# A change to a kernel

A Trainium2 kernel in Tile. Each change is traced through the code before it is run; then its result is given, and at the end why.

## The inputs

From the reference program:

~~~python
D_MODEL = 1024
BATCH = 1
SEQ = 1024
DEPTH = 2
GRID_W = 64
CTX_LEN = 256
N_MIXERS = 2
N_Q_HEADS = 16
N_KV_HEADS = 4
HEAD_DIM = 128
ATTN_WIDTH = N_Q_HEADS * HEAD_DIM
KV_WIDTH = N_KV_HEADS * HEAD_DIM
ATTN_PROJ = 2 * ATTN_WIDTH + 2 * KV_WIDTH
WINDOW = 128
BLOCK = 128
ROPE_BASE = 10000.0
CONV_WIDTH = 2 * D_MODEL
CONV_PROJ = 3 * CONV_WIDTH
CONV_K = 31
EPS = 1e-6
kernel_name = "hybrid_swa_sink_conformer_prefix_dit"
_drawn_inputs = setup_inputs
def setup_inputs(seed: int = 0) -> dict:
    key = jax.random.key(seed)
    ks = jax.random.split(key, 20)
    n_attn = (DEPTH + N_MIXERS - 1) // N_MIXERS
    n_conv = DEPTH // N_MIXERS
    nrm = jax.random.normal
    f32 = jnp.float32
    return {
        "x": nrm(ks[0], (BATCH, SEQ, D_MODEL), f32),
        "c": nrm(ks[1], (BATCH, D_MODEL), f32),
        "ctx": nrm(ks[2], (BATCH, CTX_LEN, D_MODEL), f32),
        "c_ctx": nrm(ks[3], (D_MODEL,), f32),
        "ada_w": nrm(ks[4], (DEPTH, D_MODEL, 3 * D_MODEL), f32) * D_MODEL ** -0.5,
        "ada_b": nrm(ks[5], (DEPTH, 3 * D_MODEL), f32) * 0.01,
        "norm_g": 1.0 + 0.01 * nrm(ks[6], (DEPTH, D_MODEL), f32),
        "attn_w_in": nrm(ks[7], (n_attn, D_MODEL, ATTN_PROJ), f32) * D_MODEL ** -0.5,
        "attn_sink": nrm(ks[8], (n_attn, N_Q_HEADS), f32) * 0.5,
        "attn_w_out": nrm(ks[9], (n_attn, ATTN_WIDTH, D_MODEL), f32) * ATTN_WIDTH ** -0.5,
        "conv_w_in": nrm(ks[10], (n_conv, D_MODEL, CONV_PROJ), f32) * D_MODEL ** -0.5,
        "conv_b_in": nrm(ks[11], (n_conv, CONV_PROJ), f32) * 0.01,
        "conv_dw_w": nrm(ks[12], (n_conv, CONV_K, CONV_WIDTH), f32) * CONV_K ** -0.5,
        "conv_dw_b": nrm(ks[13], (n_conv, CONV_WIDTH), f32) * 0.01,
        "conv_ln_g": 1.0 + 0.01 * nrm(ks[14], (n_conv, CONV_WIDTH), f32),
        "conv_ln_b": nrm(ks[15], (n_conv, CONV_WIDTH), f32) * 0.01,
        "conv_w_out": nrm(ks[16], (n_conv, CONV_WIDTH, D_MODEL), f32) * CONV_WIDTH ** -0.5,
        "final_g": 1.0 + 0.01 * nrm(ks[17], (D_MODEL,), f32),
    }
def setup_inputs(seed=0):
    import zlib
    import numpy as np
    out = dict(_drawn_inputs(seed))
    spreads = {}
    factors = {'ada_b': 5.506,
     'norm_g': 8.0,
     'attn_sink': 8.0,
     'conv_b_in': 54.106,
     'conv_dw_b': 64.0,
     'conv_ln_g': 64.0,
     'conv_ln_b': 64.0,
     'final_g': 31.974}
    for name, (base, spread) in spreads.items():
        noise = np.random.default_rng([zlib.crc32(name.encode()), seed]).standard_normal(out[name].shape)
        drawn = base * np.exp(spread * noise) if base else spread * noise
        out[name] = __import__('jax').numpy.asarray(drawn.astype(out[name].dtype))
    for name, factor in factors.items():
        out[name] = (out[name] * factor).astype(out[name].dtype)
    return out
~~~

## The kernel

This version passes the check below. Parts that the changes do not touch are left out, as marked.

~~~python
from contextlib import ExitStack
from collections import deque
import numpy as np
import concourse.bass as bass
import concourse.tile as tile
from concourse import mybir
from concourse._compat import with_exitstack
F32 = mybir.dt.float32
F32R = mybir.dt.float32r
AF = mybir.ActivationFunctionType
ALU = mybir.AluOpType
P = 128
D = 1024
T = 1024
CT = 256
KT = D // P
NH = 16
NG = 4
HD = 128
AW = NH * HD
KW = NG * HD
CW = 2 * D
NJ = CW // P
TAPS = 31
EPS = 1e-6
SCALE = HD ** -0.5
NEG = -1.0e30
TB = T // P
ADA_FP = ((0, 0),)
FILL = 12
DEFER = 6
EARLY = 2
FIRST = 5
EARLY_ROWS = 7
EARLY_FROM = 3
KEEP = 8
BYBLOCK = 3
ZV = (1, 4, 7)
P_COST = 1.5
D_COST = 0.75
JSPLIT = 15
ZFROM = 8
EA = 2
LOWS = 5
LATE_FROM = 7
LN_AT = (1, 6, 7)
LN1_AT = ((0, 2), (1, 0), (1, 1))
class Pages:
    def __init__(self, pool, n, tag, words):
        self.pool, self.tag, self.words = pool, tag, words
        self.free_ = deque(range(n))
        self.at = {}
        self.count = 0
    def alloc(self, dt, shape=None, name="pg"):
        if not self.free_:
            raise RuntimeError(str([t[1].name for t in self.at.values()]))
        i = self.free_.popleft()
        self.count += 1
        t = self.pool.tile([P] + list(shape or [self.words]), dt, tag=f"{self.tag}{i}",
                           name=f"{name}_{self.tag}_{self.count}", bufs=1)
        self.at[id(t)] = (i, t)
        return t
    def free(self, *ts):
        for t in ts:
            i, _ = self.at.pop(id(t))
            self.free_.append(i)
class InOrder:
    def __init__(self, tc, eng):
        self.tc, self.eng, self.on = tc, eng, False
    def __getattr__(self, name):
        f = getattr(self.eng, name)
        def call(*a, **k):
            r = f(*a, **k)
            return self.tc.keep_in_program_order(r) if self.on else r
        return call
@with_exitstack
def backbone_kernel(
    ctx_stack: ExitStack,
    tc: tile.TileContext,
    x, c, ctx, c_ctx, ada_w, ada_b, norm_g, attn_w_in, attn_sink, attn_w_out,
    conv_w_in, conv_b_in, conv_dw_w, conv_dw_b, conv_ln_g, conv_ln_b, conv_w_out, final_g,
    k_cos, k_sin, k_mask, k_ident, k_sel,
    out,
):
    nc = tc.nc
    V, A, G, PE, SY = (InOrder(tc, e) for e in (nc.vector, nc.scalar, nc.gpsimd, nc.tensor, nc.sync))
    def pin(which):
        for k, e in zip("VAGPS", (V, A, G, PE, SY)):
            e.on = k in which
    PSUM = bass.MemoryType.PSUM
    cpool = ctx_stack.enter_context(tc.tile_pool(name="cpool", bufs=1))
    pgpool = ctx_stack.enter_context(tc.tile_pool(name="pages", bufs=1))
    ps = ctx_stack.enter_context(tc.tile_pool(name="ps", bufs=2, space=PSUM))
    dr = ctx_stack.enter_context(tc.tile_pool(name="dr", bufs=1, space=bass.MemoryType.DRAM))
    pg = Pages(pgpool, 45, "page", 1024)
    hp = Pages(pgpool, 6, "half", 528)
    uid = [0]
    def nm(s):
        uid[0] += 1
        return f"{s}_{uid[0]}"
    def ps_s():
        return ps.tile([P, 1024], F32, tag="s", name=nm("pss"), bufs=2)
    oflip = [0]
    def ps_o(i=None):
        if i is None:
            oflip[0] ^= 1
            i = oflip[0]
        return ps.tile([P, 512], F32, tag=f"o{i}", name=nm("pso"), bufs=1)
    def ps_g():
        return ps.tile([P, 512], F32, tag="g", name=nm("psg"), bufs=2)
    flip = [0]
    def ps_og():
        flip[0] ^= 1
        return ps_o() if flip[0] else ps_g()
    def ctile(shape, dt, name):
        return cpool.tile(shape, dt, tag=name, name=name, bufs=1)
    def small(shape, dt=F32, name="sm", bufs=2):
        return cpool.tile(shape, dt, tag=f"{name}", name=nm(name), bufs=bufs)
    def act(out, in_, func, **kw):
        return A.activation(out=out, in_=in_, func=func, **kw)
    def tt(eng, out, a, b, op):
        return eng.tensor_tensor(out=out, in0=a, in1=b, op=op)
    def stt(out, in0, scalar, in1, op0, op1):
        return V.scalar_tensor_tensor(out=out, in0=in0, scalar=scalar, in1=in1, op0=op0, op1=op1)
    def split_lo(eng, lo, full, hi):
        return tt(eng, lo, full, hi.bitcast(F32), ALU.subtract)
    ident = ctile([P, P], F32, "ident")
    vt = ctile([P, P], F32, "vt")
    sel = ctile([P, 2], F32, "sel")
    sink = ctile([P, NH], F32, "sink")
    nsink = ctile([P, NH], F32, "nsink")
    ones = ctile([P, P], F32, "ones")
    dww = ctile([P, NJ, TAPS], F32, "dww")
# ... lines 134 to 142 left out
    def rstd_of(ssum, n, width):
        ms = small([P, width], name=f"ms{width}")
        V.tensor_scalar(out=ms, in0=ssum, scalar1=1.0 / n, scalar2=EPS, op0=ALU.mult, op1=ALU.add)
        sq = small([P, width], name=f"sq{width}")
        act(sq, ms, AF.Sqrt)
        r = small([P, width], name=f"rr{width}")
        V.reciprocal(r, sq)
        q = small([P, width], name=f"rq{width}")
        tt(V, q, r, r, ALU.mult)
        tt(V, q, q, ms, ALU.mult)
        V.tensor_scalar(out=q, in0=q, scalar1=-0.5, scalar2=1.5, op0=ALU.mult, op1=ALU.add)
        r2 = small([P, width], name=f"r2{width}")
        tt(V, r2, r, q, ALU.mult)
        return r2
    def mm3(o, wh, wl, rh, rl, start, stop):
        PE.matmul(o, wh, rh, start=start, stop=False)
        PE.matmul(o, wh, rl, start=False, stop=False)
        PE.matmul(o, wl, rh, start=False, stop=stop)
    class WStream:
        def __init__(self, srcs, nraw=2, lo_eng=None, hp=False):
            self.hp = hp
            self.srcs = srcs
            self.raw, self.hl = {}, {}
            self.nl = self.ns = 0
            self.nraw = nraw
            self.lo_eng = lo_eng or (lambda i: V)
        def load(self):
            if self.nl >= len(self.srcs) or self.nl - self.ns >= self.nraw:
                return
            i = self.nl
            r = pg.alloc(F32, [KT, P], "wraw")
            SY.dma_start(out=r, in_=self.srcs[i].rearrange("(k p) n -> p k n", p=P))
            self.raw[i] = r
            self.nl += 1
        def split(self):
            if self.ns >= self.nl:
                return
            i = self.ns
            r = self.raw.pop(i)
            h, l = pg.alloc(F32R, [KT, P], "whi"), pg.alloc(F32R, [KT, P], "wlo")
            if self.hp:
                with tc.high_priority():
                    act(h, r, AF.Copy)
                    split_lo(self.lo_eng(i), l, r, h)
            else:
                act(h, r, AF.Copy)
                split_lo(self.lo_eng(i), l, r, h)
            pg.free(r)
            self.hl[i] = (h, l)
            self.ns += 1
        def need(self, i):
            while self.ns <= i:
                self.load()
                self.split()
            return self.hl[i]
        def done(self, i):
            pg.free(*self.hl.pop(i))
    W = attn_w_in[0]
    def wcol(c0):
        return W[:, c0:c0 + P]
    wk = [wcol(AW + g * P) for g in range(NG)]
    wv = [wcol(AW + KW + g * P) for g in range(NG)]
    chunks = []
    cidx = {}
    def add_chunk(key, src):
        cidx[key] = len(chunks)
        chunks.append(src)
    for key, src in (("k", 0), wk[0]), (("q", 0), wcol(0)), (("v", 0), wv[0]):
        add_chunk(key, src)
    for h in range(NH):
        add_chunk(("z", h), wcol(AW + 2 * KW + h * P))
        if h + 1 < NH:
            add_chunk(("q", h + 1), wcol((h + 1) * P))
        if h % 4 == 3 and h + 1 < NH:
            add_chunk(("k", h // 4 + 1), wk[h // 4 + 1])
            add_chunk(("v", h // 4 + 1), wv[h // 4 + 1])
    wsA = WStream(chunks, nraw=4, lo_eng=lambda i: V if i in (2, 3) else G)
    NPR = KT // 2
    R = {}
    araw = {}
    def ada_load(pr):
        R[pr] = hp.alloc(F32, None, "arow")
        araw[pr] = [pg.alloc(F32, [2, 2, 256], "araw") for _ in range(4)]
        for i in range(4):
            for j in range(2):
                SY.dma_start(out=araw[pr][i][:, :, j],
                             in_=ada_w[0, i * 256:i * 256 + 256, j * D + pr * 256:j * D + pr * 256 + 256]
                             .rearrange("(k p) n -> p k n", p=P))
        for j in range(2):
            SY.dma_start(out=R[pr][4:5, j * 256:j * 256 + 256], in_=ada_b[0:1, j * D + pr * 256:j * D + pr * 256 + 256])
    def load_rows(src, n):
        ts = [pg.alloc(F32, [1024], "x") for _ in range(n)]
        for i in range(n):
            SY.dma_start(out=ts[i], in_=src[i * P:(i + 1) * P, :])
        return ts
    SY.dma_start(out=sel, in_=k_sel)
    xs0 = load_rows(x[0, 0:512], 4)
    ada_load(0)
    wsA.load()
    wsA.load()
    ada_load(1)
    wsA.load()
    ada_load(2)
    cx = load_rows(ctx[0], 2)
    cs = ctile([P, 16], F32, "cs")
    tp = ps_g()
    PE.transpose(tp[:, 0:32], crow, ident[0:32, 0:32])
    act(cs, tp[:, 0:16], AF.Silu)
    V.tensor_copy(vt[:, 96:112], tp[:, 16:32])
    hp.free(crow_pg)
    c4 = ctile([P, KT, 4], F32R, "c4")
    csv = cs.rearrange("p (r k) -> p k r", r=2)
    V.tensor_copy(c4[:, :, 0:2], csv)
    tt(V, c4[:, :, 2:4], csv, c4[:, :, 0:2].bitcast(F32), ALU.subtract)
    def sumsq(tok, acc):
        junk = pg.alloc(F32, [1024], "junk")
        act(junk, tok, AF.Square, accum_out=acc)
        pg.free(junk)
    def normalise(ts, engs):
        n = len(ts)
        ss = small([P, n], name=f"ssx{n}", bufs=2)
        for i in range(n):
            sumsq(ts[i], ss[:, i:i + 1])
        r = rstd_of(ss, D, n)
        for i in range(n):
            engs[i].tensor_scalar(out=ts[i], in0=ts[i], scalar1=r[:, i:i + 1], scalar2=1.0, op0=ALU.mult, op1=ALU.mult)
    mods = [ctile([P, 4, 2], F32, f"mod{pr}") for pr in range(NPR)]
    Hh, Hl = [], []
    Hc = []
    cf = ctile([P, KT, 4], F32, "cf")
    G.memset(cf[:, :, 2:4], 0.0)
    V.tensor_copy(cf[:, :, 0:2], csv)
    def modulated(psrc, dsts, s, b, n, lo_eng):
        f = pg.alloc(F32, [1024], "hf")
        V.tensor_scalar(out=f[:, 0:n], in0=psrc, scalar1=s, scalar2=b, op0=ALU.mult, op1=ALU.add)
        for dh, dl, view in dsts:
            act(dh, view(f), AF.Copy)
            split_lo(lo_eng, dl, view(f), dh)
        pg.free(f)
    def ada_split(pr):
        for i in range(4):
            if (pr, i) not in ADA_FP:
                raw = araw[pr][i]
                rv = raw.rearrange("p a b c -> p a (b c)")
                h, l = pg.alloc(F32R, [2, 512], "ahi"), pg.alloc(F32R, [2, 512], "alo")
                act(h, rv, AF.Copy)
                split_lo(V, l, rv, h)
                pg.free(raw)
                araw[pr][i] = (h, l)
# ... lines 292 to 305 left out
    def ada_cols(pr):
        rw, m = R.pop(pr), mods[pr]
        cps = ps_o(1)
        for i in range(4):
            PE.matmul(cps[:, 2 * i:2 * i + 2], rw[0:5, i * P:(i + 1) * P], sel[0:5], start=True, stop=True)
        hp.free(rw)
        with tc.high_priority():
            V.tensor_copy(m[:, 0:2], cps[:, 0:4].rearrange("p (a b) -> p a b", b=2))
            for i in range(2):
                V.tensor_scalar(out=m[:, 2 + i], in0=cps[:, 4 + 2 * i:6 + 2 * i], scalar1=1.0,
                                scalar2=vt[:, 96 + 2 * pr + i:97 + 2 * pr + i], op0=ALU.add, op1=ALU.mult)
    def turn(ts, kt, bank):
        tp = bank()
        for i in range(len(ts)):
            PE.transpose(tp[:, i * P:(i + 1) * P], ts[i][:, kt * P:(kt + 1) * P], ident)
        return tp
    def x_tile(tp, kt, half, eng):
        if half == 0:
            Hh.append(pg.alloc(F32R, [1024], "hh"))
            Hl.append(pg.alloc(F32R, [1024], "hl"))
        sl = slice(half * 512, half * 512 + 512)
        m, i = mods[kt // 2], kt % 2
        with tc.high_priority():
            modulated(tp, [(Hh[kt][:, sl], Hl[kt][:, sl], lambda f: f[:, 0:512])], m[:, 2 + i, 0:1], m[:, i, 0:1], 512, eng)
    def c_tile(kt, bank=1):
        m, i = mods[kt // 2], kt % 2
        if kt % 4 == 0:
            Hc.append((pg.alloc(F32R, [4, CT], "hch"), pg.alloc(F32R, [4, CT], "hcl")))
        h, l = (t[:, kt % 4] for t in Hc[kt // 4])
        modulated(turn(cx, kt, lambda: ps_o(bank))[:, 0:CT], [(h, l, lambda f: f[:, 0:CT])],
                  m[:, 2 + i, 1:2], m[:, i, 1:2], CT, V)
        if kt == KT - 1:
            pg.free(*cx)
    def x_mm(kt, half, acc, which):
        sl = slice(half * 512, half * 512 + 512)
        for n in which:
            w = wsA.hl[n]
            mm3(acc[n], w[0][:, kt], w[1][:, kt], Hh[kt][:, sl], Hl[kt][:, sl], kt == 0, kt == KT - 1)
# ... lines 344 to 391 left out
    def vt_split(vf, n, dh, dl):
        tp = ps_o()
        for i in range(n // P):
            PE.transpose(tp[:, i * P:(i + 1) * P], vf[:, i * P:(i + 1) * P], ident)
        t3 = tp[:, 0:n].rearrange("p (a b) -> p a b", b=P)
        act(dh, t3, AF.Copy)
        split_lo(V, dl, t3, dh)
# ... lines 399 to 410 left out
    ozd = dr.tile([NH, P, T], F32, tag="ozd", name="ozd")
# ... lines 412 to 421 left out
    def turn_vecs():
        tp = ps_o()
        PE.transpose(tp[:, 0:96], vecs[0:96], ident[0:96, 0:96])
        V.tensor_copy(vt[:, 0:96], tp[:, 0:96])
        hp.free(vecs_pg)
        tp = ps_o()
        PE.transpose(tp[:, 0:32], abrow[0:32], ident[0:32, 0:32])
        V.tensor_copy(abt, tp[:, 0:32])
        hp.free(ab_pg)
    abt = ctile([P, 32], F32, "abt")
    gd = [dr.tile([1, D], F32, tag=f"gd{i}", name=f"gd{i}") for i in range(2)]
    mod1 = ctile([P, 16], F32, "mod1")
    acc_a = mask_pg[:, 768:1024]
    ada_raw = [cpool.tile([P, n], F32, tag=t, name=t + "_raw", bufs=1)[:, 0:256]
# ... lines 436 to 438 left out
    def after(ins, anchor=anchor):
        if anchor:
            tc.add_manual_dep(ins.ins, anchor[0].ins.name, mybir.DependencyInfo(
                mybir.DependencyClass.NoSync, mybir.DependencyReason.DATA), reason="behind the softmax")
    def ada_rest():
        todo = [(l, c0) for l, c0 in [(0, 2048 + 256 * i) for i in range(4)] + [(1, 256 * i) for i in range(12)]]
        todo = [(l, c0, kt) for l, c0 in todo for kt in range(KT)]
        def load(i):
            l, c0, kt = todo[i]
            SY.dma_start(out=ada_raw[i % 2], in_=ada_w[l, kt * P:(kt + 1) * P, c0:c0 + 256])
        load(0)
        for i, (l, c0, kt) in enumerate(todo):
# ... lines 451 to 453 left out
            if kt == 0:
                after(V.tensor_scalar(out=acc_a, in0=raw, scalar1=cs[:, kt:kt + 1], scalar2=None, op0=ALU.mult))
                for b in range(2):
                    col = (c0 - 2048 if l == 0 else 1024 + c0) // P + b
                    bs = slice(b * P, b * P + P)
                    stt(acc_a[:, bs], ident, abt[:, col:col + 1], acc_a[:, bs], ALU.mult, ALU.add)
            else:
                after(stt(acc_a, raw, cs[:, kt:kt + 1], acc_a, ALU.mult, ALU.add))
            yield
            if kt < KT - 1:
# ... lines 464 to 477 left out
    NK = NJ // 2
    wolA, wolC = (dr.tile([2, NK, P, 2, 512], F32, tag=n, name=n) for n in ("wolA", "wolC"))
    def pair_rows(ap, m, kk):
        return ap[kk * 256:kk * 256 + 256, m * 512:m * 512 + 512].rearrange("(a p) n -> p a n", p=P)
    def low_parts():
        items = [(pair_rows(w, m, kk), d[m, kk]) for w, d in ((Wo, wolA), (Wp, wolC)) for m in range(2) for kk in range(NK)]
        for src, dst in items:
            raw = pg.alloc(F32, [2, 512], "low")
            SY.dma_start(out=raw, in_=src)
            yield "open"
            for b in range(2):
# ... lines 489 to 500 left out
    def proj_attn():
        st, oz = {}, {}
        todo = {"load": 0, "split": 0}
        def load(i):
            s, kk = seqB[i]
            h, m = subs[s]
            w, wl = pg.alloc(F32, [2, 512], "wo"), pg.alloc(F32R, [2, 512], "wol")
            SY.dma_start(out=w, in_=pair_rows(Wo, m, kk))
            SY.dma_start(out=wl.bitcast(F32), in_=wolA[m, kk])
            st[i] = [w, wl]
            if m == 0:
                f = pg.alloc(F32, [2, 512], "ozf")
                SY.dma_start(out=f, in_=ozd[2 * kk:2 * kk + 2, :, h * 512:h * 512 + 512].rearrange("a p n -> p a n"))
                oz[(h, kk)] = f
        def split(i):
            s, kk = seqB[i]
            h, m = subs[s]
            w, wl = st[i]
            wh = pg.alloc(F32R, [2, 512], "woh")
            act(wh, w, AF.Copy)
            pg.free(w)
            st[i] = (wh, wl)
            if m == 0:
                f = oz[(h, kk)]
                oh, ol = pg.alloc(F32R, [2, 512], "ozh"), pg.alloc(F32R, [2, 512], "ozl")
                act(oh, f, AF.Copy)
                split_lo(V, ol, f, oh)
                pg.free(f)
                oz[(h, kk)] = (oh, ol)
        def ahead(i, nl, ns):
            while todo["load"] <= min(i + nl, len(seqB) - 1):
                load(todo["load"])
                todo["load"] += 1
            while todo["split"] <= min(i + ns, len(seqB) - 1):
                split(todo["split"])
                todo["split"] += 1
        def block(s, kk, b, acc, w, o):
            for e in range(2):
                lh, ll = (t[:, e, b * P:b * P + P] for t in o)
                for a, c in ((lh, w[0]), (lh, w[1]), (ll, w[0])):
                    PE.matmul(acc, a, c[:, e], start=kk == 0 and e == 0 and a is lh and c is w[0],
                              stop=kk == NK - 1 and e == 1 and a is ll)
                    yield
        for i in range(EA):
            ahead(i, 0, -1)
            yield
        ahead(0, 1, 0)
        yield
        banks = {4: ps_g(), 5: ps_g()}
        for i in range(EARLY_ROWS):
            ahead(i, EA, min(1, EARLY_ROWS - 1 - i))
            for b in range(2):
                yield from block(0, i, b, banks[4 + b], st[i], oz[(0, i)])
# ... lines 554 to 559 left out
        for i, (s, kk) in enumerate(seqB):
            h, m = subs[s]
            acc = [banks[b] for b in ((4, 5, 0, 1), (2, 3, 4, 5), (0, 1, 4, 5), (2, 0, 3, 1))[s]]
            ahead(i, EA, 0)
            if kk == 4:
                xr = [pg.alloc(F32, [2, 512], "xr") for _ in range(2)]
# ... lines 566 to 569 left out
            if i >= len(seqB) - BYBLOCK:
                ahead(i, EA, 1)
                held.append((kk, w, o))
                bgA(s, kk)
# ... lines 574 to 581 left out
            for b in range(2 if i < EARLY_ROWS else 0, 4):
                run(block(s, kk, b, acc[b], w, o))
                if b == 2:
                    ahead(i, EA, 1)
            pg.free(*w)
            if m:
# ... lines 588 to 593 left out
    def evac0(s, b, acc, xr):
# ... lines 595 to 602 left out
        tt(V, t, acc, gbc0[0][:, ns], ALU.mult)
        tt(G if b % 2 and s < len(subs) - 1 else V, t, t, xr[b // 2][:, b % 2], ALU.add)
        if b % 2:
            pg.free(xr[b // 2])
# ... lines 607 to 610 left out
        if m == 0:
            return
        tt(V, ss[:, 0:1], ss[:, 0:1], ss[:, 1:2], ALU.add)
        r = rstd_of(ss[:, 0:1], D, 1)
        for m in range(2):
# ... lines 616 to 625 left out
    def turn_in(h, kt):
# ... lines 627 to 635 left out
        with tc.high_priority():
            modulated(tp, [(H2h[(h, kt)], H2l[(h, kt)], lambda f: f[:, 0:512].rearrange("p (n a) -> p a n", a=2))],
                      mod1[:, 8 + kt:9 + kt], mod1[:, kt:kt + 1], 512, V if h or kt % 2 == 0 else G)
        if kt % 4 == 3:
            pg.free(*(x1.pop(("n", kt // 4, i)) for i in range(2)))
    x1d = dr.tile([T, D], F32, tag="x1d", name="x1d")
# ... lines 642 to 644 left out
    def early_proj():
        pg.free(*Hh, *Hl, cos, sin)
        for v in projA:
            if v == "early":
                break
            yield
# ... lines 651 to 653 left out
    def gemm_half(wc, half, o):
        wh, wl = wc
        sl = slice(half * 512, half * 512 + 512)
        for kt in range(KT):
            PE.matmul(o, wh[:, kt], Hh[kt][:, sl], start=kt == 0, stop=False)
            yield
            PE.matmul(o, wh[:, kt], Hl[kt][:, sl], start=False, stop=False)
            yield
            PE.matmul(o, wl[:, kt], Hh[kt][:, sl], start=False, stop=kt == KT - 1)
            yield
    def rope(o, sl, dh, dl, eng):
        qe, qs, m = (hp.alloc(F32, None, "rope") for _ in range(3))
        e, w, r = qe[:, 0:512], qs[:, 0:512], m[:, 0:512]
        act(e, o, AF.Copy)
        A.dma_start(out=w[0:64], in_=e[64:128])
        A.dma_start(out=w[64:128], in_=e[0:64])
        tt(V, r, o, cos[:, sl], ALU.mult)
        tt(G, w, w, sin[:, sl], ALU.mult)
        tt(eng, r, r, w, ALU.add)
        act(dh, r, AF.Copy)
        split_lo(G, dl, r, dh)
        hp.free(qe, qs, m)
    vlate = {}
    def finish(kind, n, half, o, d):
        sl = slice(half * 512, half * 512 + 512)
        if kind in "kv" and half == 2:
            c = kvt[n][2]
            if kind == "k":
                act(c[:, 0], o[:, 0:CT], AF.Copy)
                split_lo(V, c[:, 1], o[:, 0:CT], c[:, 0])
                return None
        if kind in "qk":
            return rope(o, sl, d[0][:, sl], d[1][:, sl], G if kind == "q" and n else V)
        if kind == "z":
            act(d[:, sl], o, AF.Tanh, scale=0.5)
            stt(d[:, sl], d[:, sl], 1.0, o, ALU.add, ALU.mult)
            return None
        w = CT if half == 2 else 512
        f = hp.alloc(F32, None, "vf")
        act(f[:, 0:w], o[:, 0:w], AF.Copy)
        def tail():
            if half == 2:
                vt_split(f, CT, *(c[:, i].rearrange("p (a b) -> p a b", b=P) for i in (2, 3)))
            else:
                vt_split(f, 512, *(t[:, half * 4:half * 4 + 4] for t in d))
            hp.free(f)
        return tail
    def target(kind, n):
        if kind == "q":
            qt[n] = d = (pg.alloc(F32R, [1024], "qh"), pg.alloc(F32R, [1024], "ql"))
        elif kind == "k":
            kvt[n] = [pg.alloc(F32R, [1024], "kh"), pg.alloc(F32R, [1024], "kl"), pg.alloc(F32R, [4, CT], "kvc")]
            d = kvt[n][0:2]
        elif kind == "v":
            kvt[n] += [pg.alloc(F32R, [TB, P], "vh"), pg.alloc(F32R, [TB, P], "vl")]
            d = kvt[n][3:5]
        else:
            zt[n] = d = pg.alloc(F32, [1024], "zs")
        return d
    def gemm_ctx(wc, o):
        for kt in range(KT):
            h, l = (t[:, kt % 4] for t in Hc[kt // 4])
            for a, b in ((0, h), (0, l), (1, h)):
                PE.matmul(o[:, 0:CT], wc[a][:, kt], b, start=kt == 0 and a == 0 and b is h, stop=kt == KT - 1 and a == 1)
                yield
    PARTS = {"q": (0, 1), "z": (0, 1), "k": (0, 1, 2), "v": (2, 0, 1)}
    def job(key):
        kind, n = key
        i = cidx[key]
        wc = wsA.need(i)
        d = target(kind, n)
        wsA.load()
        late = None
        for half in PARTS[kind]:
            o = ps_g()
            gh = gemm_ctx(wc, o) if half == 2 else gemm_half(wc, half, o)
            for m, _ in enumerate(gh):
                yield
                if m == DEFER - 1 and late:
                    late()
            if half == PARTS[kind][0] and wsA.ns <= i + 1:
                wsA.split()
                wsA.load()
            late = finish(kind, n, half, o, d)
        if late:
            vlate[n] = late
        wsA.done(i)
        if key == ("v", NG - 1):
            for t in Hc:
                pg.free(*t)
    def run(gen):
        for _ in gen:
            pass
    fillq = deque()
    finished = set()
    def fill(n, until=None):
        while n > 0 and fillq and until not in finished:
            try:
                next(fillq[0][1])
                n -= 1
            except StopIteration:
                finished.add(fillq.popleft()[0])
    def enqueue(key):
        fillq.append((key, job(key)))
    ptile = {}
    def scores(h, qb):
        g = h // 4
        q = qt[h]
        kk = kvt[g]
        c = kk[2]
        k0, k1 = max(qb - 1, 0), min(qb + 1, TB - 1)
        nw = (k1 - k0 + 1) * P
        s = ps_s()
        w0 = 512 - nw
        qsl = slice(qb * P, qb * P + P)
        ksl = slice(k0 * P, k0 * P + nw)
        for n, (a, b) in enumerate(((0, 0), (0, 1), (1, 0))):
            PE.matmul(s[:, w0:512], q[a][:, qsl], kk[b][:, ksl], start=n == 0, stop=n == 2)
            PE.matmul(s[:, 512:768], q[a][:, qsl], c[:, b], start=n == 0, stop=n == 2)
        p = pg.alloc(F32, [1024], "p")
        sc8 = small([P, 3], name="sc", bufs=6)
        nmx, l0, ri = (sc8[:, i:i + 1] for i in range(3))
        w = nw + CT
        G.tensor_copy(p[:, w:w + 1], nsink[:, h:h + 1])
        sc = dict(scale=-SCALE, scalar=nsink[:, h:h + 1], op0=ALU.add, op1=ALU.min, accum_out=nmx)
        if qb == TB - 1:
            ttr = V.tensor_tensor_reduce(
                out=p[:, 0:w].rearrange("p (a b) -> p a b", a=2),
                in0=s[:, w0:768].rearrange("p (a b) -> p a b", a=2),
                in1=mask.rearrange("p (a b) -> p a b", a=2)[:, :, 0:256],
                **sc)
        else:
            ttr = V.tensor_tensor_reduce(out=p[:, 0:w], in0=s[:, w0:768], in1=mask[:, 640 - w:640], **sc)
        act(p[:, 0:w + 1], p[:, 0:w + 1], AF.Exp, bias=nmx, scale=-1.0, accum_out=l0)
        V.reciprocal(ri, l0)
        anchor_scale[:] = [G.tensor_scalar(out=p[:, 0:w], in0=p[:, 0:w], scalar1=ri, scalar2=1.0, op0=ALU.mult, op1=ALU.mult)]
        ptile[(h, qb)] = p
    def transposes(h, qb):
        p = ptile.pop((h, qb))
        k0, k1 = max(qb - 1, 0), min(qb + 1, TB - 1)
        nb = k1 - k0 + 1
        tb = ps_s()
        ql = qb % 4
        rels = []
        for kb in range(k1, k0 - 1, -1):
            rel = 1 - (kb - qb)
            rels.append(rel)
            PE.transpose(tb[:, rel * P:(rel + 1) * P], p[:, (kb - k0) * P:(kb - k0 + 1) * P], ident)
        for i in range(2):
            PE.transpose(tb[:, (3 + i) * P:(4 + i) * P], p[:, (nb + i) * P:(nb + i + 1) * P], ident)
        pg.free(p)
        tv = tb[:, 0:640].rearrange("p (a b) -> p a b", b=P)
        for r0, r1 in (((0, 2), (3, 5)) if qb == 0 else ((1, 5),) if qb == TB - 1 else ((0, 5),)):
            b0 = 1 + ql + 4 * r0
            bs = slice(b0, b0 + 4 * (r1 - r0 - 1) + 1, 4)
            act(pthi[:, bs], tv[:, r0:r1], AF.Copy)
            anchor[:] = [split_lo(V, ptlo[:, bs], tv[:, r0:r1], pthi[:, bs])]
    def pv(h, half):
        g = h // 4
        c, vh, vl = kvt[g][2:5]
        o = ps_o()
        q0 = half * 4
        work = [(*(c[:, n, i * P:i * P + P] for n in (2, 3)), slice(13 + 4 * i, 17 + 4 * i), slice(0, 512)) for i in range(2)]
        for kb in range(max(q0 - 1, 0), min(q0 + 4, TB - 1) + 1):
            qa, qz = max(kb - 1, q0), min(kb + 1, q0 + 3)
            b0 = 1 + 4 * (1 - (kb - qa)) + (qa - q0)
            n = qz - qa + 1
            if n == 1 and kb > qa:
                work.append((vh[:, kb], vl[:, kb], slice(0, 5, 4), slice(256, 512)))
            elif n == 1:
                work.append((vh[:, kb], vl[:, kb], slice(9, 22, 12), slice(0, 256)))
            else:
                work.append((vh[:, kb], vl[:, kb], slice(b0, b0 + 5 * (n - 1) + 1, 5),
                             slice((qa - q0) * P, (qz - q0 + 1) * P)))
        for n, (a, b, ps_, os_) in enumerate(work):
            last = n == len(work) - 1
            PE.matmul(o[:, os_], a, pthi[:, ps_], start=n == 0, stop=False)
            PE.matmul(o[:, os_], a, ptlo[:, ps_], start=False, stop=False)
            PE.matmul(o[:, os_], b, pthi[:, ps_], start=False, stop=last)
        sl = slice(half * 512, half * 512 + 512)
        oz = hp.alloc(F32, None, "oz")
        stt(oz[:, 0:512], o, 0.5, zt[h][:, sl], ALU.mult, ALU.mult)
        SY.dma_start(out=ozd[h, :, sl], in_=oz[:, 0:512])
        hp.free(oz)
        if half:
            pg.free(zt.pop(h))
            pg.free(*qt.pop(h))
    pin("P")
    tps = []
    while ctodo:
        c_tile(ctodo.popleft(), len(ctodo) % 2)
        if len(tps) < 2:
            tps.append(turn(xs1, len(tps), ps_g))
    d0 = [target(kind, 0) for kind in "kqv"]
    tails = []
    def finished0(half, acc, which=range(3)):
        for n in which:
            t = finish("kqv"[n], 0, half, acc[n], d0[n])
            if t:
                tails.append(t)
    finished0(0, acc0)
    for kind, n in (("k", 0), ("v", 2)):
        o = ps_g()
        for _ in gemm_ctx(wsA.hl[n], o):
            pass
        t = finish(kind, 0, 2, o, d0[n])
        if t:
            tails.append(t)
        x_tile(tps.pop(0), n // 2, 1, V)
    sa = ps_s()
    acc1 = [sa[:, 0:512], sa[:, 512:1024], ps_g()]
    for kt in range(KT):
        x_mm(kt, 1, acc1, range(3))
        if kt + 2 < KT:
            x_tile(turn(xs1, kt + 2, lambda: ps_o(kt % 2)), kt + 2, 1, G if kt % 2 else V)
        if kt >= 2 and tails:
            tails.pop(0)()
        if kt == 0:
            wsA.load()
        if kt == 5:
            pg.free(*xs1)
            wsA.split()
            scores(0, 0)
    for i in range(3):
        wsA.done(i)
    wsA.nraw = 2
    wsA.load()
    finished0(1, acc1, (2, 0, 1))
    turn_vecs()
    steps = [(h, qb) for h in range(NH) for qb in range(TB)]
    lows = low_parts()
    lstate = ["shut"]
    pvq = deque()
    enqueue(("z", 0))
    enqueue(("q", 1))
    fill(18)
    tails.pop()()
    for _ in range(2):
        next(adag)
    for i, (h, qb) in enumerate(steps):
        if qb == 0:
            for n in (() if h % 4 == 3 else (h + 1,) if h % 4 or not h else (h, h + 1)):
                enqueue(("z", n))
                if n + 1 < NH:
                    enqueue(("q", n + 1))
        if (h, qb) == (NH - 1, EARLY_FROM):
            run(lows)
            for _ in range(EA + 1):
                next(projA)
            fillq.append((("wo", 0), early_proj()))
        if lstate[0] == "open" or h and (h % 4 < 3 or qb < LOWS):
            lstate[0] = next(lows, "shut")
        nxt = steps[i + 1] if i + 1 < len(steps) else None
        regroup = nxt and nxt[1] == 0 and nxt[0] % 4 == 0
        if nxt and nxt[1] == 0:
            fill(1000, ("q", h + 1))
        if nxt and not regroup:
            scores(*nxt)
        if not regroup:
            fill(FILL)
        if pvq:
            pv(*pvq.popleft())
        if regroup:
            g = nxt[0] // 4
            old = kvt[g - 1]
            run(job(("k", g)))
            transposes(h, qb)
            run(job(("v", g)))
            pv(h, 1)
            pg.free(*old)
            scores(*nxt)
            vlate.pop(g)()
            continue
        transposes(h, qb)
        if qb % 4 == 3:
            pvq.append((h, qb // 4))
        for _ in range(2 if qb == 1 or qb == 6 and h % 2 else 1):
            next(adag, None)
    while pvq:
        fill(12)
        pv(*pvq.popleft())
    fill(1000)
    pg.free(*kvt[NG - 1])
    pg.free(mask_pg)
    def gate_rows(i):
        t = pg.alloc(F32, [1024], "gate")
        SY.dma_start(out=t, in_=gd[i].partition_broadcast(P).rearrange("p o d -> p (o d)"))
        return t
    for _ in adag:
        pass
    stt(mod1[:, 8:16], mod1[:, 8:16], 1.0, vt[:, 104:112], ALU.add, ALU.mult)
    gbc0.append(gate_rows(0))
    dwr = pg.alloc(F32, [1024], "dwr"), pg.alloc(F32, [1024], "dwr")
    for i in range(2):
        G.memset(dwr[i][0:32, :], 0.0)
        SY.dma_start(out=dwr[i][0:TAPS, :], in_=conv_dw_w[0, :, i * 1024:(i + 1) * 1024])
    def turn_taps(q):
        o = ps_o()
        for i in range(4):
            j = q * 4 + i
            PE.transpose(o[:, i * 32:(i + 1) * 32], dwr[j // 8][0:32, (j % 8) * P:(j % 8 + 1) * P], ident[0:32, 0:32])
        V.tensor_copy(dww[:, q * 4:q * 4 + 4, :], o[:, 0:128].rearrange("p (a b) -> p a b", b=32)[:, :, 0:TAPS])
        if q == 3:
            pg.free(*dwr)
            sum_taps()
    for q in range(4):
        later.append(lambda q=q: turn_taps(q))
    W1 = conv_w_in[0]
    border = []
    nz = 0
    for j in range(NJ):
        border += [("gl", j), ("a", j)]
        if ZFROM <= j < NJ - 1:
            border.append(("z", nz))
            nz += 1
    border += [("z", j) for j in range(nz, NJ)]
    off = {"a": 0, "gl": CW, "z": 2 * CW}
    boff = {"a": 0, "gl": 16, "z": 32}
    wsB = WStream(hp=True, lo_eng=lambda i: V if i % 3 == 0 and i > 3 else G, srcs=[W1[:, off[k] + j * P:off[k] + (j + 1) * P] for k, j in border])
    zsd = dr.tile([NJ, P, T], F32, tag="zsd", name="zsd")
    ubuf, usbuf = [], []
    for t in ("pthi", "ptlo"):
        f = cpool.tile([P, 5, 528], F32, tag=t, name=nm("ubuf"), bufs=1)
        ubuf += [f[:, 0:2], f[:, 2:4]]
        usbuf.append(f[:, 4])
    for u in ubuf:
        G.memset(u[:, :, 0:8], 0.0)
        G.memset(u[:, :, 520:528], 0.0)
    wsum = ctile([P, NJ, 16], F32, "wsum")
    def sum_taps():
        V.tensor_copy(wsum[:, :, 0:1], dww[:, :, 0:1])
        tt(V, wsum[:, :, 1:16], dww[:, :, 2:31:2], dww[:, :, 1:30:2], ALU.add)
    dwb2 = ctile([P, NJ], F32, "dwb2")
    V.tensor_scalar(out=dwb2, in0=vt[:, 48:64], scalar1=2.0, scalar2=None, op0=ALU.mult)
    G.memset(ones, 1.0 / CW)
    vpg = {}
    conv = {}
    dq, pq = deque(), deque()
    vsum = []
    def v2(ap):
        return ap.rearrange("p (a b) -> p a b", b=256)
    def conv_dve(j, n0, n1):
# ... lines 996 to 1000 left out
        else:
            acc = ps_s()
            e, sm = acc[:, 0:n], acc[:, 512:512 + n]
        while st["us"] is None:
            yield
        off = n0 - st["n0"]
        us = st["us"]
        last = first_sub[0] if n0 == 256 else None
        def chain(ins):
            nonlocal last
            if last is not None:
                tc.add_manual_dep(ins.ins, last.ins.name, mybir.DependencyInfo(
                    mybir.DependencyClass.NoSync, mybir.DependencyReason.DATA), reason="interleave")
            last = ins
        for i in range(16):
# ... lines 1016 to 1019 left out
            else:
                chain(stt(e, ui, w, e, ALU.mult, ALU.add))
            yield
            w = wsum[:, j, i:i + 1]
            ui = us[:, n0 + i:n0 + i + n]
            if i == 0:
                chain(V.tensor_scalar(out=sm, in0=ui, scalar1=w, scalar2=dwb2[:, j:j + 1], op0=ALU.mult, op1=ALU.add))
            else:
                chain(stt(sm, ui, w, sm, ALU.mult, ALU.add))
            yield
        while not st["done"]:
            yield
        o = st["odd"]
        if j not in vpg:
            vpg[j] = pg.alloc(F32, [2, 512], "v")
        v = vpg[j][:, :, n0:n1]
        tt(V, v[:, 1], sm, o[:, off + 1:off + n + 1], ALU.subtract)
        yield
        tt(V, v[:, 0], e, o[:, off:off + n], ALU.add)
        yield
        tt(V, v[:, 1], v[:, 1], e, ALU.subtract)
        yield
        if n1 == st["n1"]:
            hp.free(o)
        if j == 1 and not vsum:
            vsum.append(pg.alloc(F32, [2, 512], "vsum"))
        if j >= 1:
            vs = vsum[0][:, :, n0:n1]
            tt(V, vs, vpg[0][:, :, n0:n1] if j == 1 else vs, v, ALU.add)
            yield
        opened.discard((j, n0))
    def conv_pool(j, n0, n1):
        u, st = ubuf[j % 4], conv[(j, n0)]
        n = n1 - n0
        while any(k[0] == j - 2 for k in opened):
            yield
        st["us"] = us = usbuf[j % 2]
        ue = n0 + n + 15
        tt(G, us[:, n0:ue], u[:, 1, n0:ue], u[:, 0, n0 + 1:ue + 1], ALU.add)
        st["odd"] = o = hp.alloc(F32, None, "odd")
        act(o[:, 0:n + 1], u[:, 0, n0 + 1:n0 + n + 2], AF.Identity, scale=dww[:, j, 1:2], bias=vt[:, 48 + j:49 + j])
        yield
        for i in range(1, 15):
            p = hp.alloc(F32, None, "prod")
            act(p[:, 0:n + 1], u[:, 0, n0 + 1 + i:n0 + n + 2 + i], AF.Copy, scale=dww[:, j, 2 * i + 1:2 * i + 2])
            tt(G, o[:, 0:n + 1], o[:, 0:n + 1], p[:, 0:n + 1], ALU.add)
            hp.free(p)
            yield
        st["done"] = True
    opened = set()
    def conv_unit(j, n0, n1, whole=None):
        if (j, n0) not in conv:
            st = {"done": False, "us": None, "n0": n0, "n1": whole or n1}
            conv[(j, n0)] = st
            if whole and whole > n1:
                conv[(j, n1)] = st
            pq.append(conv_pool(j, n0, whole or n1))
        opened.add((j, n0))
        dq.append(conv_dve(j, n0, n1))
    rot = [0]
    budget = {"d": 0.0, "p": 0.0}
    def pump(q, key, dt, cost):
        budget[key] = min(budget[key] + dt, 30.0)
        while q and budget[key] >= cost:
            try:
                next(q[0])
                budget[key] -= cost
            except StopIteration:
                q.popleft()
    def advance(dt):
        pump(pq, "p", dt, P_COST)
        pump(dq, "d", dt, D_COST)
    def vh(j, half):
        return vpg[j][:, :, half * 256:half * 256 + 256]
    def layer_norm(half):
# ... lines 1095 to 1100 left out
        for j in range(NJ):
            v = vh(j, half)
            sub = tt(V, v, v, v2(mu), ALU.subtract)
            if not first_sub:
                first_sub.append(sub)
            if j == 0:
                act(v2(qs), v, AF.Square)
            else:
                sq = hp.alloc(F32, None, "sqv")
                act(v2(sq[:, 0:512]), v, AF.Square)
                tt(V, qs, qs, sq[:, 0:512], ALU.add)
                hp.free(sq)
            yield 1.3
# ... lines 1114 to 1126 left out
        for j in range(NJ):
            v = vh(j, half)
            tt(V, v, v, v2(rb), ALU.mult)
            act(v, v, AF.Silu, scale=vt[:, 64 + j:65 + j], bias=vt[:, 80 + j:81 + j])
            yready.add((j, half))
            yield 1.1
            if (j, half) in spilled:
# ... lines 1134 to 1141 left out
    def late_seq():
        yield from layer_norm(0)
        for j in range(JSPLIT, NJ):
            conv_unit(j, 256, 512)
        while dq or pq:
            advance(2.6)
            yield 2.6
        yield from layer_norm(1)
    lnq = deque([late_seq()])
    gates = deque()
    def ln_run(budget, opened_gates=0):
        for _ in range(opened_gates):
            gates.append(1)
        while lnq and budget > 0:
            if held_at and not gates:
                return
            if held_at:
# ... lines 1159 to 1171 left out
    zsp = pg.alloc(F32, [2, 512], "zsb")
    yready, spilled = set(), set()
    zbuf = [zsp]
    def b_mm(i, half):
        wh, wl = wsB.need(i)
        if i < FIRST or late:
            o = ps_g()
        else:
            o = ps_og()
        sl = slice(half * 512, half * 512 + 512)
        for kt in range(KT):
# ... lines 1183 to 1185 left out
            if kt == 3:
                advance(2.6)
        kind, j = border[i]
        cur[0] = i
        bias = vt[:, boff[kind] + j:boff[kind] + j + 1]
        if kind == "gl":
            with tc.high_priority():
                act(sigt[(j, half)], o, AF.Sigmoid, bias=bias)
        elif kind == "a":
            u = ubuf[j % 4]
            while any(k[0] == j - 4 for k in opened):
                advance(2.6)
            with tc.high_priority():
                stt(u[:, :, 8 + half * 256:264 + half * 256], v2(o), bias, v2(sigt[(j, half)]), ALU.add, ALU.mult)
            if j < EARLY:
                conv_unit(j, *((248, 512) if half else (0, 248)))
            elif half:
                conv_unit(j, 0, 512 if j < JSPLIT else 256, 512)
        else:
# ... lines 1205 to 1209 left out
            else:
                spilled.add((j, half))
                SY.dma_start(out=zsd[j, :, sl], in_=zs)
        late_now()
        if not late:
            advance(2.6)
    class SigHalves(dict):
        def __missing__(self, key):
            return sigp[:, key[1]]
    sigt = SigHalves()
    def late_now():
        if ("a", NJ - 1) not in border[:cur[0]]:
            return
        late0.append(1)
        if len(late0) == LATE_FROM:
            while dq or pq:
                advance(2.6)
            late.append(1)
        if late:
            ln_run(5.2, len(late) in LN_AT)
            late.append(1)
    wst, gst, x2 = {}, {}, {}
    def tok_rows(ap, h, b):
        n0 = h * 256 + b % 2 * P
        return ap.rearrange("(n a) d -> a n d", a=2)[b // 2, n0:n0 + P]
    def w_load(i):
        s, kk = seqB[i]
        m = subs[s][1]
        w, wl = pg.alloc(F32, [2, 512], "wo"), pg.alloc(F32R, [2, 512], "wol")
        SY.dma_start(out=w, in_=pair_rows(Wp, m, kk))
        SY.dma_start(out=wl.bitcast(F32), in_=wolC[m, kk])
        wst[i] = [w, wl]
    def w_split(i):
        w, wl = wst[i]
        wh = pg.alloc(F32R, [2, 512], "woh")
        act(wh, w, AF.Copy)
        pg.free(w)
        wst[i] = (wh, wl)
    def g_split(s, k):
        h, m = subs[s]
        if (h, k) not in gst:
            t = pg.alloc(F32R, [2, 2, 256], "gs")
            act(t[:, 0], vh(k, h), AF.Copy)
            split_lo(V, t[:, 1], vh(k, h), t[:, 0])
            gst[(h, k)] = t
            vdone(k, h)
    def vdone(k, h):
        if h:
            pg.free(vpg.pop(k))
    def evac1(s, b, acc):
# ... lines 1260 to 1268 left out
        tt(V, t, acc, gbc[:, ns], ALU.mult)
        tt(G if b % 2 and s < len(subs) - 1 else V, t, t, xr, ALU.add)
        if b % 2:
            pg.free(x2["xr"])
# ... lines 1273 to 1278 left out
        for m in range(2):
            t = x2[(m, b // 2)]
            tt(V if m or s == len(subs) - 1 else G, t[:, b % 2], t[:, b % 2], fg[:, m * 512:m * 512 + 512], ALU.mult)
        tt(V, ss[:, 0:1], ss[:, 0:1], ss[:, 1:2], ALU.add)
        r = rstd_of(ss[:, 0:1], D, 1)
        for m in range(2):
# ... lines 1285 to 1294 left out
    def bgB(s, kk):
        ln_run(14.0, (s, kk) in LN1_AT)
    def proj_out():
        todo = {"load": 0, "split": 0, "g": 0}
        def ahead(i, nl, ns, ng):
            while todo["load"] <= min(i + nl, len(seqB) - 1):
                w_load(todo["load"])
                todo["load"] += 1
            while todo["split"] <= min(i + ns, len(seqB) - 1):
                w_split(todo["split"])
                todo["split"] += 1
            while todo["g"] <= min(i + ng, len(seqB) - 1):
                s, kk = seqB[todo["g"]]
                for e in range(2):
                    g_split(s, 2 * kk + e)
                todo["g"] += 1
        ahead(0, 0, 0, -len(seqB))
        yield
        ahead(0, EA, 1, 0)
        yield
        ta, tb = ps_s(), ps_s()
        banks = [ta[:, 0:512], ta[:, 512:1024], tb[:, 0:512], tb[:, 512:1024], ps_g(), ps_g()]
        held = []
        for i, (s, kk) in enumerate(seqB):
            ahead(i, EA, 0, 0)
            h, m = subs[s]
            if s == 2 and kk == 0:
# ... lines 1322 to 1325 left out
            def block(b, kk=kk, wh=wh, wl=wl, gh=gh, acc=acc):
                bs = slice(b % 2 * P, b % 2 * P + P)
                for e in range(2):
                    lh, ll = gh[e][:, 0, b // 2, bs], gh[e][:, 1, b // 2, bs]
                    PE.matmul(acc[b], lh, wh[:, e], start=kk == 0 and e == 0, stop=False)
                    PE.matmul(acc[b], lh, wl[:, e], start=False, stop=False)
                    PE.matmul(acc[b], ll, wh[:, e], start=False, stop=kk == NK - 1 and e == 1)
            if i >= len(seqB) - BYBLOCK:
                ahead(i, EA, 1, 1)
                held.append(block)
                if kk == NK - 1:
# ... lines 1337 to 1341 left out
            for b in range(4):
                block(b)
                if b == 1:
                    ahead(i, EA, 1, 1)
            pg.free(wh, wl)
            for e in range(2):
                if m or (h == 0 and 2 * kk + e >= KEEP):
                    pg.free(gst.pop((h, 2 * kk + e)))
            bgB(s, kk)
            if kk == NK - 1:
                if s == 2:
                    while used:
                        pg.free(used.pop(0))
                for b in range(4):
                    evac1(s, b, acc[b])
    projB = proj_out()
    def bgA(s, kk):
        if s == 2 and kk == 6:
            wsB.load()
            wsB.load()
        if s == 3 and kk >= 5:
            wsB.split()
        for _ in range(2 if kk >= 2 else 0):
            if later:
                later.popleft()()
# ... lines 1367 to 1396 left out
    SY.dma_start(out=fg, in_=final_g.partition_broadcast(P))
    while len([1 for j, h in yready if h == 0]) < NJ:
        ln_run(5.2, 3)
    gates.clear()
    run(projB)
def _constants():
    f = np.float32
    grid_w, base, half = 64, 10000.0, HD // 2
# ... lines 1405 to 1414 left out
    prev = np.where(j >= i, f(0), f(NEG)).astype(f)
    nxt = np.where(j <= i, f(0), f(NEG)).astype(f)
    k_mask = np.concatenate([prev, z, nxt, z, z], 1)
    sel = np.zeros((P, 2), f)
    sel[[0, 2, 4], 0] = 1
    sel[[1, 3, 4], 1] = 1
    return {"k_cos": k_cos, "k_sin": k_sin, "k_mask": k_mask, "k_ident": np.eye(P, dtype=f), "k_sel": sel}
_INS = ["x", "c", "ctx", "c_ctx", "ada_w", "ada_b", "norm_g", "attn_w_in", "attn_sink", "attn_w_out",
        "conv_w_in", "conv_b_in", "conv_dw_w", "conv_dw_b", "conv_ln_g", "conv_ln_b", "conv_w_out", "final_g"]
_OUTS = [((1, T, D), "float32")]
def kernel(**inputs):
# ... lines 1426 to 1430 left out
    for name, a in named:
        arrays[f"in_{name}_dram"] = np.ascontiguousarray(a)
        args.append(nc.dram_tensor(f"in_{name}_dram", a.shape, mybir.dt.from_np(a.dtype), kind="ExternalInput").ap())
    for i, (shape, dtype) in enumerate(_OUTS):
        dt = mybir.dt.from_np(np.dtype(dtype))
        args.append(nc.dram_tensor(f"out_{i}_dram", shape, dt, kind="ExternalOutput").ap())
# ... lines 1437 to 1441 left out
~~~

## The check

Each version is built for the chip and then run in the instruction-level simulator with its race detector on. The run must end, and the outputs must be finite and agree with the reference within bounds. A version can fail by a data race, a semaphore race, a deadlock, NaN or inf, wrong values, a read of memory that it has not written, or a refusal by the build. The simulator fills memory that was never written with NaN and refuses most reads of bytes that still belong to an earlier tile. Tile gives a tile its slot at its first write; tiles of one tag take their slots in the order in which the code first writes them, while other ready work may be reordered; a deadlock over slots is found when the kernel is built.

## Change 1, to the kernel above

~~~diff
--- before.py
+++ after.py
@@ -27,7 +27,7 @@
 NEG = -1.0e30
 TB = T // P
 ADA_FP = ((0, 0),)
-FILL = 12
+FILL = (12, 15, 11)
 DEFER = 6
 EARLY = 2
 FIRST = 5
@@ -210,9 +210,11 @@
     for key, src in (("k", 0), wk[0]), (("q", 0), wcol(0)), (("v", 0), wv[0]):
         add_chunk(key, src)
     for h in range(NH):
-        add_chunk(("z", h), wcol(AW + 2 * KW + h * P))
+        zq = [(("z", h), wcol(AW + 2 * KW + h * P))]
         if h + 1 < NH:
-            add_chunk(("q", h + 1), wcol((h + 1) * P))
+            zq.insert(1 if h < 4 or h % 4 == 3 else 0, (("q", h + 1), wcol((h + 1) * P)))
+        for key, src in zq:
+            add_chunk(key, src)
         if h % 4 == 3 and h + 1 < NH:
             add_chunk(("k", h // 4 + 1), wk[h // 4 + 1])
             add_chunk(("v", h // 4 + 1), wv[h // 4 + 1])
@@ -735,6 +737,7 @@
                 wsA.split()
                 wsA.load()
             late = finish(kind, n, half, o, d)
+            ready.add((kind, n, half))
         if late:
             vlate[n] = late
         wsA.done(i)
@@ -753,6 +756,7 @@
                 n -= 1
             except StopIteration:
                 finished.add(fillq.popleft()[0])
+    ready = set()
     def enqueue(key):
         fillq.append((key, job(key)))
     ptile = {}
@@ -810,6 +814,8 @@
             anchor[:] = [split_lo(V, ptlo[:, bs], tv[:, r0:r1], pthi[:, bs])]
     def pv(h, half):
         g = h // 4
+        while ("z", h, half) not in ready:
+            fill(1)
         c, vh, vl = kvt[g][2:5]
         o = ps_o()
         q0 = half * 4
@@ -890,12 +896,13 @@
     tails.pop()()
     for _ in range(2):
         next(adag)
+    scores(0, 1)
     for i, (h, qb) in enumerate(steps):
         if qb == 0:
             for n in (() if h % 4 == 3 else (h + 1,) if h % 4 or not h else (h, h + 1)):
-                enqueue(("z", n))
-                if n + 1 < NH:
-                    enqueue(("q", n + 1))
+                for key in ((("z", n), ("q", n + 1)) if n < 4 or n % 4 == 3 else (("q", n + 1), ("z", n))):
+                    if key[1] < NH:
+                        enqueue(key)
         if (h, qb) == (NH - 1, EARLY_FROM):
             run(lows)
             for _ in range(EA + 1):
@@ -905,12 +912,13 @@
             lstate[0] = next(lows, "shut")
         nxt = steps[i + 1] if i + 1 < len(steps) else None
         regroup = nxt and nxt[1] == 0 and nxt[0] % 4 == 0
-        if nxt and nxt[1] == 0:
+        ahead = steps[i + 2] if i + 2 < len(steps) else None
+        if ahead and ahead[1] == 0:
             fill(1000, ("q", h + 1))
-        if nxt and not regroup:
-            scores(*nxt)
+        if ahead and ahead[0] // 4 == h // 4:
+            scores(*ahead)
         if not regroup:
-            fill(FILL)
+            fill(FILL[0 if h < 4 else 1 if h % 4 == 0 else 2])
         if pvq:
             pv(*pvq.popleft())
         if regroup:
@@ -923,6 +931,7 @@
             pg.free(*old)
             scores(*nxt)
             vlate.pop(g)()
+            scores(*ahead)
             continue
         transposes(h, qb)
         if qb % 4 == 3:
~~~

### Trace

1. The diff, in order.
- `FILL` becomes a tuple, indexed where `fill` is called in the step loop.
- Chunk order: for heads that are neither below 4 nor 3 mod 4, `("q", h+1)` precedes `("z", h)`.
- `job` adds `(kind, n, half)` to a new set `ready` after `finish`.
- `pv` calls `fill(1)` until `("z", h, half)` is in `ready`.
- `scores(0, 1)` moves in front of the loop.
- The enqueue order follows the chunk order.
- `ahead` is two steps on: scores run two steps early, and the forced fill moves from qb 7 to qb 6.
- The regroup adds `scores(*ahead)`. Touched: page pool (45), PSUM tags `s`, `g`, `o0/o1`, tag `sc`.

2. Do chunk indices and job order agree? `need(i)` splits sequentially, and `done(i)` pops one index. Head 4 gives chunks q5, z4; head 5 q6, z5; head 6 q7, z6; head 7 z7, q8, k2, v2. At h=4 the loop enqueues n=4, 5: q5, z4, q6, z5. At h=5 n=6: q7, z6. At h=6 n=7: z7, q8. The regroup then runs k2, v2. At the end, h=13 gives q15, z14, and h=14 gives z15, with `key[1] < NH` dropping q16, as the chunk list does. The orders match.

3. Is every score issued once and before its transpose? Preamble: (0,0) and (0,1). Step (0,0) issues (0,2). Step (3,5) issues (3,7). Step (3,6) has ahead (4,0), group 1 against 0, so none. Step (3,7) has ahead (4,1), none at the top, and the regroup issues (4,0) then (4,1). Step (4,0) issues (4,2). Step (15,5) issues (15,7), and afterwards `ahead` is None. No key is missing or doubled. Q data: at (h,6) `fill(1000, ("q", h+1))` completes q(h+1) before scores (h+1,0). At (3,6) it completes q4, which leaves the queue empty for `run(job(("k", 1)))`. K data for (4,1) comes from that complete job.

4. Can `while ("z", h, half) not in ready: fill(1)` spin for ever on an empty queue? z0 is enqueued before the loop, z4 at (4,0), z5 also at h=4, z6 at h=5, z7 at h=6, z15 at h=14. Each is in the queue or done before its `pv`. At the regroup z3 stands in front of q4, already complete. `ready` is bound before the first job is advanced. The loop ends, and `zt[h]` is written before `stt` reads it.

5. Yields, 48 per q or z job. h=4 fills 8 x 15 = 120: q5 to 48, z4 to 96, q6 at 24. `pv(4,0)` comes at 75, where z4's first half is finished on the next advance past 72. h=5 ends at 208: q6 to 144, z5 to 192, q7 at 16. h=6 ends at about 296: q7 to 240, z6 to 288, z7 at 8. `pv(6,0)` comes near 263 and is topped up a few yields by its loop. At h=7 the forced fill completes z7 and q8.

6. Does the page pool overflow, as an extra p tile and an extra q pair are now live? Exhaustion raises in `alloc` at build. Fixed in groups 1 and 2: Hh and Hl 16, Hc 4, cos and sin 2, mask 1, kvt 5 = 28. At (5,0) before `pv(4,1)`: q4, q5, q6 = 6, z4 = 1, so 7. The p tiles (5,0), (5,1), (5,2) = 3. Weights: once q6 passes its first half (yields 120 to 131), current hi/lo 2, next hi/lo 2, raw 2 = 6. Sum 44. `low_parts` holds its `low` page at "open": 45, exactly the pool. The rest of `low_parts` is partly left out; whether it holds a second page across a yield cannot be read. Its own step at (5,0) runs earlier, with 2 p tiles and 4 weight pages: 28 + 7 + 2 + 4 = 41, leaving 4 for it. (6,0) has q5, q6, q7, z5 and q7 crossing yield 24: 45 again. (9,0) and (10,0) repeat this; from h=12 Hc is free, minus 4. Group 0 is z first: 28 + 6 + 3 + 6 + 1 = 44. On the printed lines it fits with none to spare.

7. Regroup pages: 28 + q3, q4, z3 (5) + p (3,7) + new k 3 + weights 6 = 43. `transposes` frees the p tile and v adds 2, giving 44. The low stream is shut by the qb < LOWS rule once its open item ends. The added `scores(*ahead)` follows `pg.free(*old)` and pv's frees.

8. The tail. At (15,3) three `next(projA)` hold about 7 pages on 24 + 3 + 3 + 2, below 45. z15 finishes at (15,3), near yield 48 of its job, before `early_proj` frees Hh, cos and sin in queue order. By (15,5) the early rows hold about 19 pages on 6 + 3 + 3. The read of `ozd` for kk=7 comes in `ahead` at i=5, after 60 early yields. `pv(15,0)` is traced at (15,4), after about 15. The write precedes the read, so Tile records the dependency. The two `ps_g` banks of the early projection open after z15 has left the queue.

9. PSUM and ordering. Tag `s` has two slots, and the order is S(n+1), T(n-1), S(n+2), T(n). S(n+2) waits for the `tensor_tensor_reduce` of S(n+1); T(n) waits for the split of T(n-1). Both readers depend only on work traced earlier, and PE is pinned in program order, so there is no cycle. `scores(0, 1)` needs a slot held by `sa` or scores(0,0); the readers of `sa` are in `finished0`, already issued. Every matmul group keeps its own start flag on its bank: the two groups of `scores` lie in different 2 KiB banks (columns below 512 and 512 to 767), which respects the first_mm clearing that the Trainium skill describes under PSUM.

10. Small tiles: `sc` has 6 buffers, and each is consumed inside its own `scores`. `pthi`/`ptlo`: `pv(h,0)` at qb 4 still precedes `transposes(h,4)`; unchanged. Halves: `pv` allocates `oz` after its fill loop, so rope's three halves are already returned. The new local `ahead` does not reach `proj_attn` or `proj_out`, which define their own. The anchors always name instructions traced earlier. Operand forms and engines are unchanged.

11. Weighing. No data fault, missing key or cycle was found. The riskiest new access is `stt` in `pv` reading `zt[h]` now that z follows q; `while ("z", h, half) not in ready` closes it. The remaining risk is the page count of exactly 45, resting on `low_parts` holding one page. The forecast is a pass, with a build refusal as the alternative.

Verdict before the run: it passes the check (chance of passing: 83 in 100).

### Result

The version passed the check. It also gave the right result on a Trainium2 chip.

## Why change 1 passed

A near version read memory that it had not written, or went out of bounds:

~~~text
RuntimeError: Attempt to read data for sbuf tensor zs_page_272_3823 (id: 480) accessed memory that's potentially conflicting with
  - p_page_260_3592 (line 59, id: 454)
~~~

From that version to this one:

~~~diff
--- before.py
+++ after.py
@@ -738,4 +738,5 @@
                 wsA.load()
             late = finish(kind, n, half, o, d)
+            ready.add((kind, n, half))
         if late:
             vlate[n] = late
@@ -756,4 +757,5 @@
             except StopIteration:
                 finished.add(fillq.popleft()[0])
+    ready = set()
     def enqueue(key):
         fillq.append((key, job(key)))
@@ -813,4 +815,6 @@
     def pv(h, half):
         g = h // 4
+        while ("z", h, half) not in ready:
+            fill(1)
         c, vh, vl = kvt[g][2:5]
         o = ps_o()
~~~

Most exposed is `pv(h, 0)`. For heads not below 4 and not 3 mod 4, the new order runs `("q", h + 1)` before `("z", h)`, while `target` binds `zt[n]` when the z job starts, before anything writes that page. A half takes 24 yields, and its `finish` runs on the 25th advance.

At h=4, `pv(4,0)` follows 5 x 15 = 75 yields; q5 took 48, so z4 is at 27 and its first half is written. At h=6 the sum is 120 + 88 + 55 = 263; q5, z4, q6, z5 and q7 took 240, so z6 is at 23. Its page is bound but unwritten. `while ("z", h, half) not in ready:` makes two more advances, and `ready.add((kind, n, half))` after `finish` ends the loop. The `stt` reading `zt[h][:, sl]` is therefore traced after its writer.

The near version lacks exactly those lines. Its message is a read of a `zs` page whose bytes still belong to a `p` tile, which is the unwritten page recycled through `Pages`. The message names no head; h=6 is likely, being the first count that falls short. The rule comes from the checker and the message: a read traced before the tile's first write gets no dependency on that write.

The trace in hindsight. The forecast was right, by the real cause: steps 4 and 5 found z6 unfinished at `pv(6,0)` near 263 yields and named the `ready` loop that closes it. One statement in step 5 is false: "At h=7 the forced fill completes z7 and q8". The total is 298 when h=7 starts, after two topped-up yields, and 298 + 66 = 364 before the forced fill at (7,6). z7 ended at 336, so ordinary fills completed it, and the forced fill adds only q8's last 20 yields. This does no harm. Step 6's count of 45 pages rested on the left-out body of `low_parts`; the build settles that the pool suffices. The run also settles step 9's slot order and step 8's tail.

To carry over. When work that fills a tile is reordered in a yield-counted background queue, count the yields at each consumer for every head pattern, and check that a readiness test on the written half, not merely the tile's binding, guards the read.
